# A change to a kernel

A Trainium2 kernel in Tile for eight cores. Each change is traced through the code before it is run; then its result is given, and at the end why.

## The inputs

From the reference program:

~~~python
D_MODEL = 2048
BATCH = 1
SEQ = 512
DEPTH = 1
GRID_W = 64
CTX_LEN = 256
N_MIXERS = 3
N_MOD = 6
EPS = 1e-6
NEG_INF = -1e30
D_FF = 5632
FFN_CONV = 3
CHUNK = 128
A_WIDTH = 2 * D_MODEL
A_GROUPS = 16
NA_HEADS = 16
NA_HEAD_DIM = D_MODEL // NA_HEADS
NA_KH_MAX = 8
NA_KW = 16
RNN_WIDTH = D_MODEL
RNN_HEADS = 16
RNN_HEAD_DIM = RNN_WIDTH // RNN_HEADS
RNN_CONV = 4
RG_C = 8.0
N_A_LAYERS = (DEPTH + N_MIXERS - 1) // N_MIXERS
N_B_LAYERS = (DEPTH + N_MIXERS - 2) // N_MIXERS
N_C_LAYERS = (DEPTH + N_MIXERS - 3) // N_MIXERS
kernel_name = 'hybrid_interleaved_diffusion_block'
_drawn_inputs = setup_float32
def setup_float32(seed: int = 0) -> dict:
    key = jax.random.key(0)
    ks = iter(jax.random.split(key, 32))
    def nrm(shape, scale):
        return jax.random.normal(next(ks), shape, jnp.float32) * scale
    D = D_MODEL
    nA, nB, nC = N_A_LAYERS, N_B_LAYERS, N_C_LAYERS
    a0 = jax.random.uniform(next(ks), (nC, 2, RNN_WIDTH), jnp.float32, 0.9, 0.999)
    s = a0 ** (1.0 / RG_C)
    c_lam = jnp.log(s) - jnp.log1p(-s)
    return {
        'x': nrm((BATCH, SEQ, D), 1.0),
        'c': nrm((BATCH, D), 1.0),
        'ctx': nrm((BATCH, CTX_LEN, D), 1.0),
        'c_ctx': nrm((D,), 1.0),
        'ada_w': nrm((DEPTH, D, N_MOD * D), D ** -0.5),
        'ada_b': nrm((DEPTH, N_MOD * D), 0.02),
        'norm_g': 1.0 + nrm((DEPTH, 2, D), 0.05),
        'ffn_w_up': nrm((DEPTH, D, 2 * D_FF), D ** -0.5),
        'ffn_conv_w': nrm((DEPTH, FFN_CONV, 2 * D_FF), FFN_CONV ** -0.5),
        'ffn_conv_b': nrm((DEPTH, 2 * D_FF), 0.02),
        'ffn_w_down': nrm((DEPTH, D_FF, D), D_FF ** -0.5),
        'a_w_in': nrm((nA, D, 2 * A_WIDTH), D ** -0.5),
        'a_g_v': 1.0 + nrm((nA, A_WIDTH), 0.05),
        'a_w_s': nrm((nA, A_GROUPS, CHUNK, CHUNK), CHUNK ** -0.5),
        'a_b_s': nrm((nA, A_GROUPS, CHUNK), 0.1),
        'a_w_out': nrm((nA, A_WIDTH, D), A_WIDTH ** -0.5),
        'b_w_qkv': nrm((nB, D, 3 * D), D ** -0.5),
        'b_rpb': nrm((nB, NA_HEADS, 2 * NA_KH_MAX - 1, 2 * NA_KW - 1), 0.2),
        'b_w_out': nrm((nB, D, D), D ** -0.5),
        'c_w_in': nrm((nC, D, 2 * RNN_WIDTH), D ** -0.5),
        'c_conv_w': nrm((nC, RNN_CONV, RNN_WIDTH), RNN_CONV ** -0.5),
        'c_conv_b': nrm((nC, RNN_WIDTH), 0.02),
        'c_w_gate': nrm((nC, 2, 2, RNN_HEADS, RNN_HEAD_DIM, RNN_HEAD_DIM), RNN_HEAD_DIM ** -0.5),
        'c_b_gate': nrm((nC, 2, 2, RNN_HEADS, RNN_HEAD_DIM), 0.1),
        'c_lam': c_lam,
        'c_w_out': nrm((nC, RNN_WIDTH, D), RNN_WIDTH ** -0.5),
        'final_g': 1.0 + nrm((D,), 0.05),
    }
def setup_float32(seed=0):
    import zlib
    import numpy as np
    out = dict(_drawn_inputs(seed))
    spreads = {}
    factors = {'ffn_conv_b': 5.166}
    for name, (base, spread) in spreads.items():
        noise = np.random.default_rng([zlib.crc32(name.encode()), seed]).standard_normal(out[name].shape)
        drawn = base * np.exp(spread * noise) if base else spread * noise
        out[name] = jnp.asarray(drawn.astype(out[name].dtype))
    for name, factor in factors.items():
        out[name] = (out[name] * factor).astype(out[name].dtype)
    return out
def setup_inputs():
    return {k: jnp.asarray(v).astype(jnp.bfloat16) for k, v in setup_float32(0).items()}
~~~

## The kernel

This version passes the check below.

~~~python
from concourse import mybir
import concourse.bass as bass
from concourse.masks import make_identity
BF = mybir.dt.bfloat16
F32 = mybir.dt.float32
AF = mybir.ActivationFunctionType
ALU = mybir.AluOpType
AX = mybir.AxisListType
ET = mybir.EngineType
C8 = ("core_a", "core_b", "hbm")
EPS = 1e-6
GROUP = [list(range(8))]
def input_shard_spec():
    return {
        "x": (None, None, C8),
        "norm_g": (None, None, C8),
        "ffn_w_down": (None, None, C8),
        "a_g_v": (None, C8),
        "a_w_s": (None, C8, None, None),
        "a_b_s": (None, C8, None),
        "a_w_out": (None, None, C8),
        "final_g": (C8,),
    }
def kernel(tc, ins, outs):
    nc = tc.nc
    order = {ET.PE, ET.SP, ET.Pool, ET.Activation, ET.DVE}
    with (
        tc.sbuf_pool(name="big", bufs=1) as big,
        tc.sbuf_pool(name="one", bufs=1) as one,
        tc.sbuf_pool(name="wk", bufs=2) as wk,
        tc.psum_pool(name="ps", bufs=6) as ps,
        tc.psum_pool(name="pm", bufs=2) as pm,
        tc.manual_schedule(engines=order),
    ):
        body(tc, nc, ins, outs, big, one, wk, ps, pm)
def body(tc, nc, ins, outs, big, one, wk, ps, pm):
    V, S, P, T = nc.vector, nc.scalar, nc.gpsimd, nc.tensor
    H0, U0, W0, O0, N0, T0 = 0, 50176, 95232, 129024, 145600, 161984
    n_all = big.tile([128, 8, 2, 512], BF, name="n_all", offset=H0)
    h_all = [
        [big.tile([128, 8, 2, 256], BF, name=f"h_all{h}{g}", offset=H0 + 16384 + 16384 * h + 8192 * g) for g in range(2)]
        for h in range(2)
    ]
    ada01 = big.tile([128, 16, 2, 256], BF, name="ada01", offset=U0)
    ada2 = big.tile([128, 16, 256], BF, name="ada2", offset=U0 + 16384)
    ada3 = big.tile([128, 16, 256], BF, name="ada3", offset=U0 + 24576)
    ada4 = big.tile([128, 16, 256], BF, name="ada4", offset=U0 + 32768)
    ada5 = big.tile([128, 16, 256], BF, name="ada5", offset=W0 + 25600)
    winv = big.tile([128, 16, 512], BF, name="winv", offset=W0)
    winu = big.tile([128, 16, 512], BF, name="winu", offset=W0 + 16384)
    wout = big.tile([128, 32, 256], BF, name="wout", offset=O0)
    n2_all = big.tile([128, 8, 2, 512], BF, name="n2_all", offset=N0)
    ident = one.tile([128, 128], BF, name="ident")
    make_identity(nc, ident[:])
    ones = one.tile([128, 128], BF, name="ones")
    V.memset(ones[:], 1.0)
    mhalf = one.tile([128, 4], F32, name="mhalf")
    V.memset(mhalf[:], -0.5)
    loads = []
    def after(i, j):
        tc.add_manual_dep(
            i.ins, j.ins.name,
            mybir.DependencyInfo(mybir.DependencyClass.Sync, mybir.DependencyReason.DATA),
            reason="pace loads",
        )
    def load(out, in_, depth=4):
        i = nc.sync.dma_start(out=out, in_=in_)
        if depth:
            if len(loads) >= depth:
                after(i, loads[-depth])
            loads.append(i)
        return i
    x_tok = one.tile([128, 4, 256], BF, name="x_tok")
    cT = one.tile([128, 16], BF, name="cT")
    rowsA = one.tile([9, 256], BF, name="rowsA")
    pid = nc.sync.partition_id()
    S.dma_start(out=x_tok[:], in_=ins["x"][0].rearrange("(t p) d -> p t d", p=128))
    warm = one.tile([128, 1], F32, name="warm")
    S.activation(out=warm[:], in_=ones[:, 0:1], func=AF.Tanh)
    S.dma_start(out=cT[:], in_=ins["c"][0].rearrange("(p j) -> p j", p=128))
    junk = big.tile([128, 256], BF, name="junk", offset=T0)
    junka = big.tile([128, 256], BF, name="junka", offset=T0 + 512)
    xs = one.tile([128, 4], F32, name="xs")
    for t in range(4):
        if t % 2:
            xsq = S.activation(out=junka[:], in_=x_tok[:, t], func=AF.Square, scale=2048.0**-0.5, accum_out=xs[:, t : t + 1])
        else:
            V.scalar_tensor_tensor(
                out=junk[:], in0=x_tok[:, t], scalar=1.0 / 2048.0, in1=x_tok[:, t],
                op0=ALU.mult, op1=ALU.mult, accum_out=xs[:, t : t + 1],
            )
    S.dma_start(out=rowsA[0:2, :], in_=ins["norm_g"][0])
    apid = nc.scalar.partition_id()
    S.dma_start(
        out=rowsA[2:8, :],
        in_=ins["ada_b"][0].rearrange("(m d) -> m d", m=6)[:, bass.ds(apid * 256, 256)],
    )
    ada = ins["ada_w"][0].rearrange("(p j) (m d) -> p j m d", p=128, m=6)
    for q in range(4):
        for m in range(2):
            i = load(
                ada01[:, 4 * q : 4 * q + 4, m, :], ada[:, 4 * q : 4 * q + 4, m, bass.ds(pid * 256, 256)],
                depth=4,
            )
            if q == 2 and m == 0:
                after(i, xsq)
    win = ins["a_w_in"][0].rearrange("(k p) c -> p k c", p=128)
    wv = []
    def load_winv(odd, q, depth):
        ks = slice(4 * q + odd, 4 * q + odd + 3, 2)
        wv.append(load(winv[:, ks, :], win[:, ks, bass.ds(pid * 512 + 4096, 512)], depth=depth))
    load_winv(0, 0, 4)
    load_winv(0, 1, 4)
    gate_b = {}
    def load_gate_bias(m):
        gate_b[m] = one.tile([128, 256], BF, name=f"gate_b{m}")
        load(
            gate_b[m][:],
            ins["ada_b"][0][bass.ds(pid * 256 + 2048 * m, 256)].unsqueeze(0).to_broadcast([128, 256]), depth=0,
        )
    load_gate_bias(2)
    ws_raw = one.tile([128, 2, 128], BF, name="ws_raw")
    load(ws_raw[:], ins["a_w_s"][0].rearrange("g p q -> p g q"), depth=0)
    gv_rows = one.tile([4, 128], BF, name="gv_rows")
    gv_load = load(gv_rows[:], ins["a_g_v"][0].rearrange("(j p) -> j p", p=128), depth=0)
    for odd, q, depth in ((0, 2, 1), (0, 3, 2), (1, 0, 2), (1, 1, 3), (1, 2, 3), (1, 3, 3)):
        load_winv(odd, q, depth)
    bs_bc = one.tile([128, 2, 128], BF, name="bs_bc")
    load(
        bs_bc[:],
        ins["a_b_s"][0].rearrange("g p -> (g p)").unsqueeze(0).to_broadcast([128, 256]).rearrange("c (g p) -> c g p", g=2),
        depth=0,
    )
    for q in range(8):
        load(winu[:, 2 * q : 2 * q + 2, :], win[:, 2 * q : 2 * q + 2, bass.ds(pid * 512, 512)])
    def load_ada(m, t, qs):
        for q in qs:
            load(t[:, 4 * q : 4 * q + 4, :], ada[:, 4 * q : 4 * q + 4, m, bass.ds(pid * 256, 256)])
    load_ada(2, ada2, range(4))
    load_ada(3, ada3, range(4))
    load_ada(4, ada4, range(2))
    wo = ins["a_w_out"][0].rearrange("(k p) d -> p k d", p=128)
    for q in range(8):
        load(wout[:, 4 * q : 4 * q + 4, :], wo[:, 4 * q : 4 * q + 4, :])
    load_ada(4, ada4, range(2, 4))
    tanh_c = one.tile([128, 16], F32, name="tanh_c")
    S.activation(out=tanh_c[:], in_=cT[:], func=AF.Tanh, scale=0.5)
    sc32 = one.tile([128, 16], F32, name="sc32")
    V.scalar_tensor_tensor(out=sc32[:], in0=tanh_c[:], scalar=1.0, in1=cT[:], op0=ALU.add, op1=ALU.mult)
    scf = one.tile([128, 16], F32, name="scf")
    V.tensor_scalar(out=scf[:], in0=sc32[:], scalar1=0.5, scalar2=None, op0=ALU.mult)
    sc = one.tile([128, 16], BF, name="sc")
    V.tensor_scalar(out=sc[:], in0=sc32[:], scalar1=0.5, scalar2=None, op0=ALU.mult)
    xs_all = one.tile([128, 8, 4], F32, name="xs_all")
    vs_all = [one.tile([128, 8, 2], F32, name=f"vs_all{h}") for h in range(2)]
    s2_all = [one.tile([128, 8, 1], F32, name=f"s2_all{t}") for t in range(4)]
    shared1 = [xs_all[:], n_all[:]] + [t[:] for t in vs_all]
    shared_b = [n2_all[:]] + [t[:] for p in h_all for t in p] + [t[:] for t in s2_all]
    def bcast(cc, sem, dst, src, pat, acq=None):
        n = cc.remote_dma_broadcast_einops(dst, src, remote_sem=sem, repeat=pat)
        cc.wait_inc(sem, n, acquire=[dst if acq is None else acq])
    def rstd(mean, width, name):
        r = one.tile([128, width], F32, name="r" + name)
        P.tensor_tensor(out=r[:], in0=mean, in1=mhalf[:, 0:width], op=ALU.pow)
        return r
    def mean_eps(parts, n):
        tot = wk.tile([128, 1], F32, name="tot", tag="tot")
        jr = wk.tile([128, n], F32, name="jr", tag=f"jr{n}")
        one_n = ones[:, 0:n]
        jr_o = jr[:]
        if len(parts.shape) == 3:
            one_n, jr_o = (a.rearrange("p (r k) -> p r k", r=8) for a in (one_n, jr_o))
        V.scalar_tensor_tensor(
            out=jr_o, in0=parts, scalar=EPS / n, in1=one_n, op0=ALU.add, op1=ALU.mult, accum_out=tot[:]
        )
        return tot
    def bigps(name):
        return ps.tile([128, 512], F32, name=name, tag="b")
    def smallps(name, dt=F32):
        return pm.tile([128, 512 if dt == F32 else 1024], dt, name=name, tag="m")
    with tc.collective(replica_groups=GROUP, shared_outs=shared1, sems=9) as cc:
        sem = iter(cc.sems)
        bcast(cc, next(sem), xs_all[:], xs[:], "R p f -> S p R f")
        xtot = one.tile([128, 4], F32, name="xtot")
        V.tensor_reduce(out=xtot[:], in_=xs_all[:].rearrange("p r t -> p t r"), axis=AX.X, op=ALU.add)
        V.tensor_scalar(out=xtot[:], in0=xtot[:], scalar1=EPS, scalar2=None, op0=ALU.add)
        rx = rstd(xtot[:], 4, "x")
        xn = big.tile([128, 4, 256], BF, name="xn", offset=T0 + 12288)
        for t in range(4):
            V.tensor_scalar(out=xn[:, t], in0=x_tok[:, t], scalar1=rx[:, t : t + 1], scalar2=None, op0=ALU.mult)
        mods = one.tile([128, 6, 2], F32, name="mods")
        def matvec(t, ms, js):
            for j in js:
                for m in ms:
                    T.matmul(
                        mp[t][:, 0:1] if m else mp_shift[:, t : t + 1],
                        lhsT=ada01[:, j, m, 128 * t : 128 * t + 128], rhs=sc[:, j : j + 1],
                        start=(j == 0 and (m == 1 or t == 0)), stop=(j == 15 and (m == 1 or t == 1)),
                    )
        def finish_mods(psum, m0, n):
            V.tensor_tensor(
                out=mods[:, m0 : m0 + n, :],
                in0=psum[:, 0 : 2 * n].rearrange("p (m t) -> p m t", t=2),
                in1=colA[:, :, 2 + m0 : 2 + m0 + n].rearrange("p t m -> p m t"),
                op=ALU.add,
            )
        mp_shift = smallps("mp_shift")
        mp = [bigps(f"mp{t}") for t in range(2)]
        for t in range(2):
            matvec(t, range(2), range(0, 8))
        colp = smallps("colp", BF)
        for t in range(2):
            T.transpose(colp[:, 8 * t : 8 * t + 8], rowsA[0:8, 128 * t : 128 * t + 128], ident[0:8, 0:8])
        colA = one.tile([128, 2, 8], F32, name="colA")
        V.tensor_copy(colA[:], colp[:, 0:16].rearrange("p (t v) -> p t v", t=2))
        g1b = one.tile([128, 2], F32, name="g1b")
        V.scalar_tensor_tensor(out=g1b[:], in0=colA[:, :, 3], scalar=1.0, in1=colA[:, :, 0], op0=ALU.add, op1=ALU.mult)
        for t in range(2):
            matvec(t, range(2), range(8, 12))
        xtp = []
        def x_transpose(d):
            tp = bigps(f"xtp{d}")
            tpb = tp[:].bitcast(BF)
            for t in range(4):
                T.transpose(tpb[:, 128 * t : 128 * t + 128], xn[:, t, 128 * d : 128 * d + 128], ident[:])
            xtp.append(tpb)
        x_transpose(0)
        vp = [bigps(f"vp{i}") for i in range(2)]
        def idle(n):
            x0 = x_tok[:, 0:2, :].rearrange("p t d -> p (t d)")
            T.matmul(vp[1][:, 0:n], lhsT=ones[:], rhs=x0[:, 0:n], start=True, stop=True)
        for t in range(2):
            matvec(t, [0], range(12, 16))
        idle(384)
        for t in range(2):
            matvec(t, [1], range(12, 16))
        x_transpose(1)
        for n in (512, 512, 512, 384):
            idle(n)
        vp += [bigps(f"vp{2 + i}") for i in range(2)]
        gs0 = one.tile([128, 2], F32, name="gs0")
        n_my = big.tile([128, 2, 512], BF, name="n_my", offset=T0 + 14336)
        def finish_scale(d):
            V.scalar_tensor_tensor(
                out=gs0[:, d : d + 1], in0=mp[d][:, 0:1], scalar=colA[:, d, 0:1], in1=g1b[:, d : d + 1],
                op0=ALU.mult, op1=ALU.add,
            )
        x_first = one.tile([128, 256], BF, name="x_first")
        V.tensor_copy(x_first[:], xtp[0][:, 0:256])
        V.tensor_tensor(out=mods[:, 0, :], in0=mp_shift[:, 0:2], in1=colA[:, :, 2], op=ALU.add)
        finish_scale(0)
        for t in range(4):
            hs = slice(128 * t, 128 * t + 128)
            V.tensor_scalar(out=n_my[:, 0, hs], in0=(x_first if t < 2 else xtp[0])[:, hs], scalar1=gs0[:, 0:1], scalar2=mods[:, 0, 0:1], op0=ALU.mult, op1=ALU.add)
            bcast(cc, next(sem), n_all[:, :, 0, hs], n_my[:, 0, hs], "R p f -> S p R f")
        finish_scale(1)
        for h in range(2):
            hs = slice(256 * h, 256 * h + 256)
            ni = S.activation(out=n_my[:, 1, hs], in_=xtp[1][:, hs], func=AF.Identity, scale=gs0[:, 1:2], bias=mods[:, 0, 1:2])
            after(ni, wv[4] if h else gv_load)
            bcast(cc, next(sem), n_all[:, :, 1, hs], n_my[:, 1, hs], "R p f -> S p R f")
        conv_rows = big.tile([4, 1408], BF, name="conv_rows", offset=T0 + 13312)
        cw, cb = ins["ffn_conv_w"][0], ins["ffn_conv_b"]
        for c0, src, n in ((0, (pid * 704), 704), (704, (pid * 704 + 5632) + 640, 64), (768, (pid * 704 + 5632), 640)):
            load(conv_rows[0:3, c0 : c0 + n], cw[:, bass.ds(src, n)], depth=0)
            load(conv_rows[3:4, c0 : c0 + n], cb[:, bass.ds(src, n)], depth=0)
        part = {}
        todo = []
        def queue_mod(m, src, n=16, merge=False):
            f = [one.tile([128, 256], F32, name=f"pf{i}", tag=f"pf{m % 2}{i}") for i in range(2)]
            o = [wk.tile([128, 256], BF, name=f"pb{m}{i}", tag=f"pb{i}") for i in range(2)]
            part[m] = o[0:1] if merge else o
            def step(j):
                i = j % 2
                dst = o[i] if j >= n - 2 and not merge else f[i]
                if j < 2:
                    V.tensor_scalar(out=dst[:], in0=src[:, j], scalar1=scf[:, j : j + 1], scalar2=None, op0=ALU.mult)
                else:
                    V.scalar_tensor_tensor(
                        out=dst[:], in0=src[:, j], scalar=scf[:, j : j + 1], in1=f[i][:], op0=ALU.mult, op1=ALU.add
                    )
                if merge and j == n - 1:
                    P.tensor_tensor(out=o[0][:], in0=f[0][:], in1=f[1][:], op=ALU.add)
            todo.extend([lambda j=j: step(j) for j in range(n)])
        def drain(n):
            for _ in range(min(n, len(todo))):
                todo.pop(0)()
        v_sb = big.tile([128, 4, 512], BF, name="v_sb", offset=T0)
        vss = [one.tile([128, 2], F32, name=f"vss{h}") for h in range(2)]
        junk5 = big.tile([128, 512], BF, name="junk5", offset=T0 + 12288)
        rv = []
        def v_mm(vp, t, kts):
            for kt in kts:
                T.matmul(
                    vp[:], lhsT=n_all[:, kt // 2, kt % 2, 128 * t : 128 * t + 128],
                    rhs=winv[:, kt, :], start=(kt == 0), stop=(kt == 15),
                )
        def v_out(h, vp, steps=0):
            for i in range(2):
                t = 2 * h + i
                S.activation(out=v_sb[:, t], in_=vp[i][:], func=AF.Gelu_apprx_tanh)
                V.scalar_tensor_tensor(
                    out=junk5[:], in0=v_sb[:, t], scalar=1.0 / 4096.0, in1=v_sb[:, t],
                    op0=ALU.mult, op1=ALU.mult, accum_out=vss[h][:, i : i + 1],
                )
                if i == 0:
                    drain(steps)
            bcast(cc, next(sem), vs_all[h][:], vss[h][:], "R p f -> S p R f")
        evens, odds = range(0, 16, 2), range(1, 16, 2)
        for n in (slice(0, 4), slice(4, 6), slice(6, 8)):
            for t in range(4):
                v_mm(vp[t], t, evens[n])
        for kt in odds:
            for t in range(2):
                v_mm(vp[t], t, [kt])
        v_out(0, vp[0:2])
        v_mm(vp[2], 2, odds)
        gvp = smallps("gvp", BF)
        T.transpose(gvp[:, 0:4], gv_rows[:], ident[0:4, 0:4])
        for g in range(2):
            T.transpose(gvp[:, 128 + 128 * g : 256 + 128 * g], ws_raw[:, g], ident[:])
        gvc = one.tile([128, 4], F32, name="gvc")
        V.tensor_copy(gvc[:], gvp[:, 0:4])
        wsT = one.tile([128, 2, 128], BF, name="wsT")
        V.tensor_copy(wsT[:], gvp[:, 128:384].rearrange("p (g q) -> p g q", g=2))
        v_mm(vp[3], 3, odds)
        def v_rstd(h, steps=0):
            vt = one.tile([128, 2], F32, name=f"vt{h}")
            V.tensor_reduce(out=vt[:], in_=vs_all[h][:].rearrange("p r t -> p t r"), axis=AX.X, op=ALU.add)
            V.tensor_scalar(out=vt[:], in0=vt[:], scalar1=EPS, scalar2=None, op0=ALU.add)
            r = rstd(vt[:], 2, f"v{h}")
            drain(steps)
            w = big.tile([128, 2, 2, 128], BF, name=f"wsr{h}", offset=T0 + 16384 + 1024 * h)
            for i in range(2):
                for g in range(2):
                    V.tensor_scalar(out=w[:, i, g], in0=wsT[:, g], scalar1=r[:, i : i + 1], scalar2=None, op0=ALU.mult)
            return w
        w0 = v_rstd(0)
        queue_mod(2, ada2, merge=True)
        v_out(1, vp[2:4], 4)
    with tc.collective(replica_groups=GROUP, shared_outs=shared_b, sems=12) as cc:
        sem = iter(cc.sems)
        u_sb = big.tile([128, 4, 512], BF, name="u_sb", offset=T0 + 4096)
        h_my = big.tile([128, 4, 512], BF, name="h_my", offset=T0 + 8192)
        def u_mm(h, jp):
            hs = slice(256 * h, 256 * h + 256)
            up = bigps(f"up{h}{jp}")
            for jj in range(2):
                j = 2 * jp + jj
                for kt in range(16):
                    T.matmul(
                        up[:, 256 * jj : 256 * jj + 256],
                        lhsT=winu[:, kt, 128 * j : 128 * j + 128],
                        rhs=n_all[:, kt // 2, kt % 2, hs], start=(kt == 0), stop=(kt == 15),
                    )
            S.activation(
                out=u_sb[:, 2 * jp : 2 * jp + 2, hs], in_=up[:].rearrange("p (j f) -> p j f", j=2),
                func=AF.Gelu_apprx_tanh,
            )
        def mix(h, g, w):
            mx = bigps(f"mx{h}{g}")
            st = wk.tile([128, 2, 256], BF, name="st", tag=f"st{g}")
            for jj in range(2):
                j = 2 * g + jj
                for i in range(2):
                    T.matmul(
                        mx[:, 256 * jj + 128 * i : 256 * jj + 128 * i + 128],
                        lhsT=v_sb[:, 2 * h + i, 128 * j : 128 * j + 128],
                        rhs=w[:, i, g], start=True, stop=True,
                    )
            for jj in range(2):
                j = 2 * g + jj
                V.scalar_tensor_tensor(
                    out=st[:, jj].rearrange("p (n q) -> p n q", n=2),
                    in0=mx[:, 256 * jj : 256 * jj + 256].rearrange("p (n q) -> p n q", n=2),
                    scalar=gvc[:, j : j + 1],
                    in1=bs_bc[:, g, :].unsqueeze(1).to_broadcast([128, 2, 128]),
                    op0=ALU.mult, op1=ALU.add,
                )
            return st
        def h_out(h, g, st):
            hs = slice(256 * h, 256 * h + 256)
            js = slice(2 * g, 2 * g + 2)
            V.tensor_tensor(out=h_my[:, js, hs], in0=st[:], in1=u_sb[:, js, hs], op=ALU.mult)
            if h + g < 2:
                h_send(h, g)
        def h_send(h, g):
            hs = slice(256 * h, 256 * h + 256)
            js = slice(2 * g, 2 * g + 2)
            bcast(cc, next(sem), h_all[h][g][:], h_my[:, js, hs], "R p j f -> S p R j f")
        def gate_row(m, dt):
            bp = smallps(f"gp{m}")
            T.matmul(bp[:, 0:256], lhsT=ones[:], rhs=part[m][0][:], start=True, stop=True)
            bc = one.tile([128, 256], dt, name=f"gate{m}")
            V.tensor_tensor(out=bc[:], in0=bp[:, 0:256], in1=gate_b[m][:], op=ALU.add)
            return bc
        for g in range(2):
            u_mm(0, g)
            if g == 0:
                drain(3)
                st = [mix(0, 0, w0)]
                h_out(0, 0, st[0])
                st.append(mix(0, 1, w0))
                w1 = v_rstd(1, 2)
                drain(4)
            else:
                h_out(0, 1, st[1])
                queue_mod(3, ada3)
                drain(8)
        st = [mix(1, g, w1) for g in range(2)]
        drain(9)
        u_mm(1, 0)
        h_out(1, 0, st[0])
        queue_mod(4, ada4, 14)
        drain(7)
        u_mm(1, 1)
        h_out(1, 1, st[1])
        gate2 = gate_row(2, F32)
        drain(1)
        wupA = big.tile([128, 16, 2, 320], BF, name="wupA", offset=U0)
        wupB = big.tile([128, 16, 2, 384], BF, name="wupB", offset=U0 + 20480)
        wdn = big.tile([128, 44, 256], BF, name="wdn", offset=W0)
        wup = ins["ffn_w_up"][0].rearrange("(k p) c -> p k c", p=128)
        gcol, vcol = pid * 704, pid * 704 + 5632
        def load_a(q, i):
            ks = slice(4 * q, 4 * q + 4)
            load(wupA[:, ks, i, :], wup[:, ks, bass.ds((gcol, vcol)[i] + 384, 320)], depth=3)
        load_a(0, 0)
        load_a(1, 0)
        x2 = one.tile([128, 4, 256], F32, name="x2")
        ss2 = one.tile([128, 4], F32, name="ss2")
        x2n = big.tile([128, 4, 256], BF, name="x2n", offset=T0)
        n2_my = big.tile([128, 2, 512], BF, name="n2_my", offset=T0 + 2048)
        yps = {}
        b_order = [(jp, r, jj) for rs in (range(6), (6,), (7,)) for jp in range(2) for r in rs for jj in range(2)]
        def b_mm(t, lo, hi):
            if t not in yps:
                yps[t] = bigps(f"yp{t}")
            for n in range(lo, hi):
                jp, r, jj = b_order[n] if t < 2 else (n // 16, (n // 2) % 8, n % 2)
                T.matmul(
                    yps[t][:, 0:256], lhsT=h_all[t // 2][jp][:, r, jj, 128 * (t % 2) : 128 * (t % 2) + 128],
                    rhs=wout[:, 4 * r + 2 * jp + jj, :], start=(n == 0), stop=(n == 31),
                )
        last_sq = [None]
        def b_sum(t):
            tmp = wk.tile([128, 256], F32, name="ytmp", tag="ytmp")
            V.tensor_tensor(out=tmp[:], in0=yps[t][:, 0:256], in1=gate2[:], op=ALU.mult)
            V.tensor_tensor(out=x2[:, t], in0=tmp[:], in1=x_tok[:, t], op=ALU.add)
            junkf = wk.tile([128, 256], F32, name="jf", tag="jf")
            last_sq[0] = S.activation(out=junkf[:], in_=x2[:, t], func=AF.Square, scale=2048.0**-0.5, accum_out=ss2[:, t : t + 1])
            bcast(cc, next(sem), s2_all[t][:], ss2[:, t : t + 1], "R p f -> S p R f")
        def load_behind(t, *pieces):
            for k, (q, i) in enumerate(pieces):
                load_a(q, i)
                if k == 0:
                    after(loads[-1], last_sq[0])
        def b_norm(t, steps=0):
            tot = mean_eps(s2_all[t][:, :, 0], 8)
            r2 = rstd(tot[:], 1, f"t{t}")
            drain(steps)
            V.tensor_scalar(out=x2n[:, t], in0=x2[:, t], scalar1=r2[:], scalar2=None, op0=ALU.mult)
        def b_transpose(t):
            ts = slice(128 * t, 128 * t + 128)
            tp = smallps(f"x2tp{t}", BF)
            for d in range(2):
                T.transpose(tp[:, 128 * d : 128 * d + 128], x2n[:, t, 128 * d : 128 * d + 128], ident[:])
            S.activation(out=n2_my[:, 0, ts], in_=tp[:, 0:128], func=AF.Identity, scale=gs2[:, 0:1], bias=mods[:, 3, 0:1])
            V.tensor_scalar(out=n2_my[:, 1, ts], in0=tp[:, 128:256], scalar1=gs2[:, 1:2], scalar2=mods[:, 3, 1:2], op0=ALU.mult, op1=ALU.add)
            bcast(cc, next(sem), n2_all[:, :, :, ts], n2_my[:, :, ts], "R p d f -> S p R d f")
        cwc = one.tile([128, 11, 4], F32, name="cwc")
        b_mm(0, 0, 32)
        b_sum(0)
        drain(len(todo) - 2)
        h_send(1, 1)
        load_behind(0, (2, 0))
        b_norm(0, 2)
        for t in range(1, 4):
            b_mm(t, 0 if t == 1 else 6, 32)
            b_sum(t)
            if t == 1:
                load_behind(1, (3, 0), (0, 1))
            if t == 2:
                load_behind(2, (1, 1), (2, 1), (3, 1))
                for q in range(4):
                    load(ada5[:, 4 * q : 4 * q + 4, :], ada[:, 4 * q : 4 * q + 4, 5, bass.ds(pid * 256, 256)], depth=2)
                for q in range(8):
                    ks = slice(2 * q, 2 * q + 2)
                    for i, c0 in enumerate((gcol, vcol)):
                        load(wupB[:, ks, i, :], wup[:, ks, bass.ds(c0, 384)], depth=2 if q < 2 else 4)
                load_gate_bias(5)
                fg_bc = one.tile([128, 256], BF, name="fg_bc")
                load(fg_bc[:], ins["final_g"][:].unsqueeze(0).to_broadcast([128, 256]), depth=0)
                wd = ins["ffn_w_down"][0].rearrange("(r c) d -> c r d", r=8)
                load(wdn[0:64, 0:4, :], wd[640:704].rearrange("c (m b) d -> b c m d", b=2)[0])
                load(wdn[64:128, 0:4, :], wd[640:704].rearrange("c (m b) d -> b c m d", b=2)[1])
                for i in (3, 4, 0, 1, 2):
                    for q in range(2):
                        load(wdn[:, 4 + 8 * i + 4 * q : 8 + 8 * i + 4 * q, :], wd[128 * i : 128 * i + 128, 4 * q : 4 * q + 4])
            if t < 3:
                b_mm(t + 1, 0, 6)
                if t == 1:
                    mp34 = smallps("mp34")
                    for k in range(4):
                        for i in range(2):
                            T.matmul(
                                mp34[:, k : k + 1], lhsT=part[3 + k // 2][i][:, 128 * (k % 2) : 128 * (k % 2) + 128],
                                rhs=ones[:, 0:1], start=(i == 0), stop=(i == 1 and k < 2),
                            )
                        for j in (14, 15) if k >= 2 else ():
                            T.matmul(
                                mp34[:, k : k + 1], lhsT=ada4[:, j, 128 * (k - 2) : 128 * (k - 2) + 128],
                                rhs=sc[:, j : j + 1], start=False, stop=(j == 15),
                            )
                    finish_mods(mp34, 3, 2)
                    gs2 = one.tile([128, 2], F32, name="gs2")
                    V.scalar_tensor_tensor(out=gs2[:], in0=mods[:, 4, :], scalar=1.0, in1=colA[:, :, 1], op0=ALU.add, op1=ALU.mult)
                b_transpose(t - 1)
                b_norm(t)
        cwp = smallps("cwp", BF)
        for i in range(11):
            T.transpose(cwp[:, 4 * i : 4 * i + 4], conv_rows[:, 128 * i : 128 * i + 128], ident[0:4, 0:4])
        V.tensor_copy(cwc[:], cwp[:, 0:44].rearrange("p (i v) -> p i v", v=4))
        def up_w(name, kt):
            if name == "mx":
                return wmx[:, kt, :]
            s_, i = int(name[0] == "v"), int(name[1])
            if i >= 3:
                return wupA[:, kt, s_, 128 * (i - 3) : 128 * (i - 3) + 128]
            return wupB[:, kt, s_, 128 * i : 128 * i + 128]
        par = {n: i for i, n in enumerate(["g0", "g1", "g2", "g3", "g4", "mx", "v0", "v1", "v2", "v3", "v4"])}
        zp = {}
        def up_mm(name, cs, kts=range(16)):
            if name not in zp:
                zp[name] = bigps("z" + name)
            for kt in kts:
                T.matmul(
                    zp[name][:, cs], lhsT=up_w(name, kt), rhs=n2_all[:, kt // 2, kt % 2, cs],
                    start=(kt == 0), stop=(kt == 15),
                )
        up_mm("g3", slice(0, 128))
        b_transpose(2)
        b_norm(3)
        up_mm("g3", slice(128, 256))
        up_mm("g4", slice(0, 256))
        b_transpose(3)
        wmx = big.tile([128, 16, 128], BF, name="wmx", offset=T0 + 14336)
        V.tensor_copy(wmx[:].rearrange("p k (s c) -> p k s c", s=2), wupA[:, :, :, 256:320])
        for nme in ("v3", "v4", "mx"):
            up_mm(nme, slice(0, 256))
        queue_mod(5, ada5, merge=True)
        drain(16)
    h2_all = [big.tile([128, 8, 512], BF, name=f"h2_all{i}", offset=H0 + 8192 * i) for i in range(5)]
    mix_all = big.tile([128, 9, 512], BF, name="mix_all", offset=H0 + 40960)
    fin_all = [big.tile([128, 8, 129], F32, name=f"fin_all{t}", offset=O0 + 4128 * t) for t in range(3)]
    fin_h = big.tile([128, 8, 131], F32, name="fin_h", offset=O0 + 12384)
    fin_l = big.tile([128, 131], F32, name="fin_l", offset=T0 + 16416)
    shared2 = [t[:] for t in h2_all] + [mix_all[:]] + [t[:] for t in fin_all] + [fin_h[:]]
    with tc.collective(replica_groups=GROUP, shared_outs=shared2, sems=12) as cc:
        sem = iter(cc.sems)
        groups = (slice(0, 128), slice(128, 208), slice(208, 256))
        split = groups[2].start
        cvn = [0]
        def conv(name):
            z, i = zp[name], par[name]
            k = cvn[0] % 4
            cvn[0] += 1
            t = big.tile([128, 512], F32, name="cv" + name, offset=T0 + 2048 * k)
            S.activation(out=t[:], in_=z[:], func=AF.Identity, scale=cwc[:, i, 1:2], bias=cwc[:, i, 3:4])
            V.scalar_tensor_tensor(out=t[:, 1:512], in0=z[:, 0:511], scalar=cwc[:, i, 0:1], in1=t[:, 1:512], op0=ALU.mult, op1=ALU.add)
            V.scalar_tensor_tensor(out=t[:, 0:511], in0=z[:, 1:512], scalar=cwc[:, i, 2:3], in1=t[:, 0:511], op0=ALU.mult, op1=ALU.add)
            return t
        def finish_mixed():
            t = conv("mx")
            sg = wk.tile([64, 512], BF, name="sgm", tag="sg")
            S.activation(out=sg[:], in_=t[0:64, :], func=AF.Silu)
            vm = wk.tile([64, 512], BF, name="vm", tag="st1")
            S.activation(out=vm[:], in_=t[64:128, :], func=AF.Copy)
            hm = big.tile([64, 512], BF, name="h2m", offset=T0 + 8192)
            V.tensor_tensor(out=hm[:], in0=sg[:], in1=vm[:], op=ALU.mult)
            both, n = next(sem), 0
            for dst in (mix_all[0:64, 1:9, :], mix_all[64:128, 0:8, :]):
                n += cc.remote_dma_broadcast_einops(dst, hm[:], remote_sem=both, repeat="R p f -> S p R f")
            cc.wait_inc(both, n, acquire=[mix_all[:]])
        def finish_g(i):
            t = conv(f"g{i}")
            sg = wk.tile([128, 512], BF, name=f"sg{i}", tag="sg")
            S.activation(out=sg[:], in_=t[:], func=AF.Silu)
            return sg
        def finish_v(i, sg):
            t = conv(f"v{i}")
            hm = big.tile([128, 512], BF, name=f"h2_{i}", offset=T0 + 9216 + 1024 * i)
            V.tensor_tensor(out=hm[:], in0=sg[:], in1=t[:], op=ALU.mult)
            bcast(cc, next(sem), h2_all[i][:], hm[:], "R p f -> S p R f")
        h1 = slice(256, 512)
        sgs = {}
        for i in (3, 4):
            up_mm(f"g{i}", h1)
            sgs[i] = finish_g(i)
            up_mm(f"v{i}", h1)
            finish_v(i, sgs[i])
        up_mm("mx", h1)
        finish_mixed()
        gate5 = gate_row(5, BF)
        x2hl = wk.tile([128, 2, 256 - split], BF, name="x2hl", tag="ytmp")
        S.copy(out=x2hl[:, 0], in_=x2[:, 3, split:256])
        V.tensor_tensor(out=x2hl[:, 1], in0=x2[:, 3, split:256], in1=x2hl[:, 0], op=ALU.subtract)
        def scale_wdn(lo, hi):
            V.tensor_tensor(
                out=wdn[:, lo:hi], in0=wdn[:, lo:hi],
                in1=gate5[:].unsqueeze(1).to_broadcast([128, hi - lo, 256]), op=ALU.mult,
            )
        chunks = [(28, 32), (32, 36), (36, 40), (40, 44), (0, 4), (4, 8), (8, 12), (12, 16), (16, 20), (20, 24), (24, 28)]
        for i in range(3):
            up_mm(f"g{i}", slice(0, 512))
            sgs[i] = finish_g(i)
            up_mm(f"v{i}", slice(0, 512))
            if i == 2:
                for ch in chunks[8:]:
                    scale_wdn(*ch)
            finish_v(i, sgs[i])
            if i < 2:
                for ch in chunks[4 * i : 4 * i + 4]:
                    scale_wdn(*ch)
        dps = {}
        def d_mm(t, pieces, cs=slice(0, 256)):
            key = (t, cs.start)
            if key not in dps:
                dps[key] = bigps(f"dp{t}_{cs.start}")
            o = dps[key][:, 0 : cs.stop - cs.start]
            ts = slice(128 * t, 128 * t + 128)
            if cs.start == split:
                for i in range(2):
                    T.matmul(o, lhsT=ident[:], rhs=x2hl[:, i], start=(i == 0), stop=False)
            for pc in pieces:
                for r in range(8 if pc >= 0 else 4):
                    if pc < 0:
                        l, k = mix_all[:, 2 * r + 1, ts], r
                    else:
                        l, k = h2_all[pc][:, r, ts], 4 + 8 * pc + r
                    T.matmul(o, lhsT=l, rhs=wdn[:, k, cs], start=(cs.start != split and pc == 3 and r == 0), stop=(pc == 2 and r == 7))
            return o
        fin_my = big.tile([128, 3, 129], F32, name="fin_my", offset=T0 + 14336)
        def d_out(o, msg, dst, x2t):
            x3 = wk.tile([128, 256], F32, name="x3", tag="st0")
            V.tensor_tensor(out=x3[:], in0=o, in1=x2t, op=ALU.add)
            jf = wk.tile([128, 256], F32, name="jf", tag="jf")
            S.activation(out=jf[:], in_=x3[:], func=AF.Square, scale=2048.0**-0.5, accum_out=msg[:, 128:129])
            V.tensor_tensor(out=msg[:, 0:128].bitcast(BF), in0=x3[:], in1=fg_bc[:], op=ALU.mult)
            bcast(cc, next(sem), dst, msg, "R p f -> S p R f")
        def d_out_group(k):
            cs = groups[k]
            o = d_mm(3, full, cs)
            n = cs.stop - cs.start
            if k < 2:
                x3 = wk.tile([128, n], F32, name="x3", tag="st0")
                V.tensor_tensor(out=x3[:], in0=o, in1=x2[:, 3, cs], op=ALU.add)
                o = x3[:]
            jf = wk.tile([128, n], F32, name="jf", tag="jf")
            S.activation(out=jf[:], in_=o, func=AF.Square, scale=2048.0**-0.5, accum_out=fin_l[:, 128 + k : 129 + k])
            ws = slice(cs.start // 2, cs.stop // 2)
            i = V.tensor_tensor(out=fin_l[:, ws].bitcast(BF), in0=o, in1=fg_bc[:, cs], op=ALU.mult)
            if k == 2:
                ws = slice(ws.start, 131)
            bcast(cc, next(sem), fin_h[:, :, ws], fin_l[:, ws], "R p f -> S p R f")
            return i
        def rstd_act(mean, name):
            r = one.tile([128, 1], F32, name="r" + name)
            S.activation(out=r[:], in_=mean, func=AF.Abs_reciprocal_sqrt)
            return r
        def store_last():
            tot = mean_eps(fin_h[:, :, 128:131], 24)
            r3 = rstd_act(tot[:], "f3")
            o = big.tile([128, 8, 256], BF, name="o3", offset=T0 + 4096)
            rows = outs[0][0, 384:512, :].rearrange("p (r d) -> p r d", r=8)
            src = fin_h[:, :, 0:128]
            for lo, hi, on_act in ((0, 2, False), (2, 7, False), (7, 8, True)):
                hs = slice(lo, hi)
                if on_act:
                    S.activation(out=o[:, hs], in_=src[:, hs].bitcast(BF), func=AF.Copy, scale=r3[:])
                else:
                    V.tensor_scalar(out=o[:, hs], in0=src[:, hs].bitcast(BF), scalar1=r3[:], scalar2=None, op0=ALU.mult)
                q = S if on_act else nc.sync
                q.dma_start(out=rows[:, hs], in_=o[:, hs])
        def scaled(t, on_act):
            f = fin_all[t]
            tot = mean_eps(f[:, :, 128], 8)
            r3 = rstd_act(tot[:], f"f{t}")
            o = big.tile([128, 8, 256], BF, name=f"o{t}", offset=T0 + 4096 * (t % 2))
            V.tensor_scalar(out=o[:, 0:4], in0=f[:, 0:4, 0:128].bitcast(BF), scalar1=r3[:], scalar2=None, op0=ALU.mult)
            if on_act:
                S.activation(out=o[:, 4:8], in_=f[:, 4:8, 0:128].bitcast(BF), func=AF.Copy, scale=r3[:])
            else:
                V.tensor_scalar(out=o[:, 4:8], in0=f[:, 4:8, 0:128].bitcast(BF), scalar1=r3[:], scalar2=None, op0=ALU.mult)
            return o
        def store(t, o, queue, behind=None):
            rows = outs[0][0, 128 * t : 128 * t + 128, :].rearrange("p (r d) -> p r d", r=8)
            for h, q in enumerate((nc.sync, queue)):
                i = q.dma_start(out=rows[:, 4 * h : 4 * h + 4], in_=o[:, 4 * h : 4 * h + 4])
                if behind is not None:
                    after(i, behind)
        early, full = [3, 4, -1, 0, 1], [3, 4, -1, 0, 1, 2]
        d_mm(0, early)
        d_mm(1, early)
        for t in range(2):
            d_out(d_mm(t, [2]), fin_my[:, t, :], fin_all[t][:], x2[:, t])
        for t in range(2):
            store(t, scaled(t, True), S)
        d_out(d_mm(2, full), fin_my[:, 2, :], fin_all[2][:], x2[:, 2])
        d_out_group(0)
        o2 = scaled(2, False)
        d_out_group(1)
        last = d_out_group(2)
        store(2, o2, nc.sync, last)
        store_last()
~~~

## The check

Each version is built for the chip and then run in the instruction-level simulator with its race detector on. The run must end, and the outputs must be finite and agree with the reference within bounds. A version can fail by a data race, a semaphore race, a deadlock, NaN or inf, wrong values, a read of memory that it has not written, or a refusal by the build. The simulator fills memory that was never written with NaN and refuses most reads of bytes that still belong to an earlier tile. Tile gives a tile its slot at its first write; tiles of one tag take their slots in the order in which the code first writes them, while other ready work may be reordered; a deadlock over slots is found when the kernel is built.

## Change 1, to the kernel above

~~~diff
--- before.py
+++ after.py
@@ -259,11 +259,11 @@
             ni = S.activation(out=n_my[:, 1, hs], in_=xtp[1][:, hs], func=AF.Identity, scale=gs0[:, 1:2], bias=mods[:, 0, 1:2])
             after(ni, wv[4] if h else gv_load)
             bcast(cc, next(sem), n_all[:, :, 1, hs], n_my[:, 1, hs], "R p f -> S p R f")
-        conv_rows = big.tile([4, 1408], BF, name="conv_rows", offset=T0 + 13312)
+        conv_rows = big.tile([8, 768], BF, name="conv_rows", offset=T0 + 13312)
         cw, cb = ins["ffn_conv_w"][0], ins["ffn_conv_b"]
-        for c0, src, n in ((0, (pid * 704), 704), (704, (pid * 704 + 5632) + 640, 64), (768, (pid * 704 + 5632), 640)):
-            load(conv_rows[0:3, c0 : c0 + n], cw[:, bass.ds(src, n)], depth=0)
-            load(conv_rows[3:4, c0 : c0 + n], cb[:, bass.ds(src, n)], depth=0)
+        for r, c0, src, n in ((0, 0, (pid * 704), 704), (0, 704, (pid * 704 + 5632) + 640, 64), (4, 0, (pid * 704 + 5632), 640)):
+            load(conv_rows[r : r + 3, c0 : c0 + n], cw[:, bass.ds(src, n)], depth=0)
+            load(conv_rows[r + 3 : r + 4, c0 : c0 + n], cb[:, bass.ds(src, n)], depth=0)
         part = {}
         todo = []
         def queue_mod(m, src, n=16, merge=False):
@@ -405,7 +405,7 @@
                 drain(4)
             else:
                 h_out(0, 1, st[1])
-                queue_mod(3, ada3)
+                queue_mod(3, ada3, merge=True)
                 drain(8)
         st = [mix(1, g, w1) for g in range(2)]
         drain(9)
@@ -502,10 +502,11 @@
                 if t == 1:
                     mp34 = smallps("mp34")
                     for k in range(4):
-                        for i in range(2):
+                        parts = part[3 + k // 2]
+                        for i in range(len(parts)):
                             T.matmul(
-                                mp34[:, k : k + 1], lhsT=part[3 + k // 2][i][:, 128 * (k % 2) : 128 * (k % 2) + 128],
-                                rhs=ones[:, 0:1], start=(i == 0), stop=(i == 1 and k < 2),
+                                mp34[:, k : k + 1], lhsT=parts[i][:, 128 * (k % 2) : 128 * (k % 2) + 128],
+                                rhs=ones[:, 0:1], start=(i == 0), stop=(k < 2),
                             )
                         for j in (14, 15) if k >= 2 else ():
                             T.matmul(
@@ -518,8 +519,9 @@
                 b_transpose(t - 1)
                 b_norm(t)
         cwp = smallps("cwp", BF)
-        for i in range(11):
-            T.transpose(cwp[:, 4 * i : 4 * i + 4], conv_rows[:, 128 * i : 128 * i + 128], ident[0:4, 0:4])
+        for i in range(6):
+            n = 8 if i < 5 else 4
+            T.transpose(cwp[:, 8 * i : 8 * i + n], conv_rows[0:n, 128 * i : 128 * i + 128], ident[0:n, 0:n])
         V.tensor_copy(cwc[:], cwp[:, 0:44].rearrange("p (i v) -> p i v", v=4))
         def up_w(name, kt):
             if name == "mx":
@@ -528,7 +530,7 @@
             if i >= 3:
                 return wupA[:, kt, s_, 128 * (i - 3) : 128 * (i - 3) + 128]
             return wupB[:, kt, s_, 128 * i : 128 * i + 128]
-        par = {n: i for i, n in enumerate(["g0", "g1", "g2", "g3", "g4", "mx", "v0", "v1", "v2", "v3", "v4"])}
+        par = {"mx": 10} | {f"{n}{i}": 2 * i + k for i in range(5) for k, n in enumerate("gv")}
         zp = {}
         def up_mm(name, cs, kts=range(16)):
             if name not in zp:
@@ -674,7 +676,7 @@
             o = big.tile([128, 8, 256], BF, name="o3", offset=T0 + 4096)
             rows = outs[0][0, 384:512, :].rearrange("p (r d) -> p r d", r=8)
             src = fin_h[:, :, 0:128]
-            for lo, hi, on_act in ((0, 2, False), (2, 7, False), (7, 8, True)):
+            for lo, hi, on_act in ((0, 2, False), (2, 6, False), (6, 8, True)):
                 hs = slice(lo, hi)
                 if on_act:
                     S.activation(out=o[:, hs], in_=src[:, hs].bitcast(BF), func=AF.Copy, scale=r3[:])
~~~

### Trace

1. The diff, hunk by hunk.
 - `conv_rows` goes from [4, 1408] to [8, 768] at the same offset. Its six loads get a row base `r`.
 - `queue_mod(3, ada3)` gains `merge=True`. This touches tags `pf10`, `pf11`, `pb0`, `pb1` and adds one GpSimd add.
 - The `mp34` loop runs over `len(parts)` and changes `stop`. It touches one bank of tag `m`.
 - The `cwp` transposes go from eleven of 4 rows to five of 8 and one of 4. The bank is the same.
 - `par` gets a new index map into `cwc`.
 - `store_last` splits 0-2, 2-6, 6-8 instead of 0-2, 2-7, 7-8, within tile `o3`.

2. Bytes of `conv_rows`. One row takes 768*2 = 1536 B, from T0+13312 to T0+14848; before it took 2816 B, to T0+16128. `xn` lies at T0+12288..14336 and `n_my` at T0+14336..16384. Does the new tile meet a neighbour that the old one missed? Its byte range is a prefix of the old one, but it now has partitions 4 to 7 too. Both earlier tiles are written on all 128 partitions, so the wait for their release concerns the same readers: the normalising ops of `xn`, the `tensor_scalar`, ACTIVATE and broadcasts of `n_my`. All of these come earlier in the code than the loads, so the wait points backwards. After it, `wmx` at T0+14336..18432 still overlaps the last 512 B of `conv_rows`, and the rest of its range follows `n_my` and `wsr0`/`wsr1`. `wmx` is first written after the `cwp` transposes. `junk5` ends at T0+13312, exactly where `conv_rows` starts.

3. Who writes the bytes the transposes read? Trip 1: rows 0-2 and row 3, columns 0:704, from `pid*704`. Trip 2: rows 0-3, columns 704:768, from `pid*704+5632+640`. Trip 3: rows 4-6 and row 7, columns 0:640, from `pid*704+5632`. Unwritten are rows 4-7, columns 640:768. Transpose i=0 reads [0:8, 0:128], i=2 reads [0:8, 256:384], i=4 reads [0:8, 512:640]: all written. For i=5, `n` is 4, so it reads [0:4, 640:768], which is 64 gate columns and 64 value columns. The unwritten corner is never touched.

4. Are the transposes legal? The operands start at partition 0, the input is [8, 128], and the identity is `ident[0:8, 0:8]`. Output columns are 0:8, 8:16, ..., 32:40, then 40:44. The Trainium skill's PSUM page says a transpose of 2-byte elements writes pairs as a 4-byte word, correct where runs are even and start on 4 bytes. The starts are 0, 16, 32, 48, 64, 80 B and the lengths 8 or 4, so each element lands at its place. Such a transpose clears bits but not data, and nothing accumulates in this bank. The copy reads columns 0:44, all written.

5. Does `par` match? Viewed as `(i v)` with v=4, columns 8i..8i+3 are entry 2i (rows 0-3, gate block i) and 8i+4..8i+7 are entry 2i+1 (value block i). Columns 40:44 are entry 10. The comprehension gives g0=0, v0=1, g2=4, v2=5, g4=8, v4=9, and `mx`=10. In each entry taps are at 0, 1, 2 and bias at 3, as `conv` reads them. The mixed entry holds gate channels in partitions 0-63 and value channels in 64-127, matching `wmx` filled as `(s c)`. All eleven names used have a key.

6. Loop names: `r` and `n` are now assigned in `body`. Could a nested function pick them up? `rstd`, `v_rstd`, `d_mm`, `bcast`, `b_mm` and `d_out_group` bind their own. `parts` in `mean_eps` is a parameter. Nothing leaks.

7. The merge of mod 3. `part[3] = o[0:1]`. With n=16, step 14 now writes `f[0]`, step 15 writes `f[1]`, then `P.tensor_tensor(out=o[0][:], in0=f[0][:], in1=f[1][:])`. The operands are SBUF only, fp32 in and bf16 out, so GpSimd is allowed them; the VectorE-to-GpSimd dependency runs through tracked tiles. Steps 14 and 15 update `f[i]` in place with identical access patterns, as steps 2 to 13 do.

8. Is every step drained before `mp34`? Mod 2: 4+3+2+4 = 13 steps done, 3 left. Queueing mod 3 makes 19; `drain(8)` finishes mod 2 and does 5 of mod 3; `drain(9)` brings it to 14. Queueing mod 4 makes 2+14; `drain(7)` does steps 14 and 15 of mod 3, with its GpSimd add, and 5 of mod 4. `drain(1)`, then `drain(len(todo) - 2)` with 8 left does 6, then `b_norm(0, 2)` does 2: 14 of 14. The `mp34` block at t=1 comes later.

9. Slots under the merge. `pb0` has two slots, first written in the order mod 2, 3, 4, 5. Mod 4's `o[0]` needs mod 2's, whose last reader is `gate_row(2)`. Mod 4's `o[0]` is first written at step 12; `gate_row(2)` comes after only 5 steps, so the reader is earlier in code. Mod 5's needs mod 3's, read by `mp34`, also earlier. `pb1` now has only mod 4 as writer. `pf1x` is reused by mod 5 after the GpSimd add of mod 3, which stands far in front. Could the added GpSimd instruction block its queue? It waits only for VectorE steps already issued, and those need no later GpSimd work. No cycle forms.

10. The `mp34` flags. k=0 and 1: one matmul, start=True, stop=True. k=2 and 3: `parts` has two entries; i=0 start, i=1 continues, then j=14, 15 with stop at 15. Mod 4 has n=14, so steps 12 and 13 write both `o` tiles. Each group ends before the next column's start clears the bank's bits, so no partial sum is lost. The sum over 128 partitions of the merged tile equals the former sum of two tiles up to one bf16 rounding.

11. `store_last`. VectorE writes 0:2 and 2:6, ScalarE 6:8; together they cover 0..7 once. ScalarE reads `fin_h[:, 6:8, 0:128]` as bf16, [128, 2, 256], matching `o[:, 6:8]`; its DMA follows on its own queue with a tracked dependency on that tile. `r3` is ready before both. No count of broadcasts or semaphores changes.

12. Weighing. The riskiest new access is the eight-row read of `conv_rows`, whose lower right corner is unwritten; `n = 8 if i < 5 else 4` keeps it out. Next is the shortened `part[3]`, closed by `range(len(parts))` and the drain count. No fault remains, so the forecast is that the version passes.

Verdict before the run: it passes the check (chance of passing: 95 in 100).

### Result

The version passed the check.

## Why change 1 passed

A near version deadlocked:

~~~text
concourse.bass_interp.DeadlockException: Deadlock detected!
Tile wupA_708 (needed by I-711, InstDMACopy from kernel.py::67) is waiting for a slot of tag 'offset=50176 bytes=20480 bufs=1 align_bytes=32' of pool 'big' (bufs=1); live tiles on the bytes of that tag's free slots: ada2_117.
Tile junk5_365 (needed by I-415, InstTensorScalarPtr from kernel.py::302) is waiting for a slot of tag 'offset=174272 bytes=1024 bufs=1 align_bytes=32' of pool 'big' (bufs=1); live tiles on the bytes of that tag's free slots: conv_rows_355.
If tiles on the same bytes must be live at the same time, give one of them other bytes, for example with offset= or a larger ring window.
[cut]
~~~

From that version to this one:

~~~diff
--- before.py
+++ after.py
@@ -260,5 +260,5 @@
             after(ni, wv[4] if h else gv_load)
             bcast(cc, next(sem), n_all[:, :, 1, hs], n_my[:, 1, hs], "R p f -> S p R f")
-        conv_rows = big.tile([8, 768], BF, name="conv_rows", offset=T0 + 14336 - 1536)
+        conv_rows = big.tile([8, 768], BF, name="conv_rows", offset=T0 + 13312)
         cw, cb = ins["ffn_conv_w"][0], ins["ffn_conv_b"]
         for r, c0, src, n in ((0, 0, (pid * 704), 704), (0, 704, (pid * 704 + 5632) + 640, 64), (4, 0, (pid * 704 + 5632), 640)):
~~~

The place most easily broken is the lower edge of `conv_rows`. `junk5` occupies T0+12288 to T0+13312, and `offset=T0 + 13312` starts `conv_rows` exactly where it ends.

`conv_rows` is filled before the first `v_out`, and its last readers are the `cwp` transposes, far behind it in the code. It is therefore still live whenever `junk5` is written.

The near version put it at `T0 + 14336 - 1536`, that is T0+12800, so 512 B overlapped `junk5`. Its message shows this. `junk5_365`, at offset 174272 (T0+12288) with 1024 bytes, waits for bytes held by live `conv_rows_355`. The sum of squares in `v_out` could not be issued, and the transposes that would free `conv_rows` stand behind it. The other line, `wupA_708` waiting for `ada2_117`, is likely a consequence: the `queue_mod(2, ada2, merge=True)` steps come after the blocked VectorE write.

The deciding rule, that a tile waits while a live tile holds any of its bytes, comes from the message. At the passing offset the upper end, T0+14848, reaches into `n_my`, whose users come earlier in the code, and into `wmx`, first written after the transposes. Those waits point backwards.

On a chip. No chip run of this version is shown, and a pass in the simulator leaves that open.

The trace in hindsight. The forecast was right. Step 2 decided it, with "`junk5` ends at T0+13312, exactly where `conv_rows` starts", though it did not add that `junk5` is first written while `conv_rows` is live. The same step is false in "the same readers: the normalising ops of `xn`, the `tensor_scalar`, ACTIVATE": those write the tiles. The readers are the `x_transpose` transposes and the `n_my` broadcasts, also earlier in code. Step 6 is loose in "`r` and `n` are now assigned in `body`": only `r` is new there, since `n` already was a loop name. The counts of steps 8 and 10 recount correctly. The pass settles, in the simulator, the unwritten corner, the merged part and the slot order.

To carry over. When a long-lived tile with a fixed offset is reshaped or moved, compute both ends in bytes and check every neighbour first written between its load and its last read, because one shared byte there deadlocks the build when the last read cannot go ahead of that neighbour's write, as here under `manual_schedule`.
